# A change to a kernel

A Trainium2 kernel in raw Bass. Each change is traced through the code before it is run; then its result is given, and at the end why.

## The inputs

From the reference program:

~~~python
D_MODEL = 1024
BATCH = 1
SEQ = 512
DEPTH = 1
PLE_DIM = 256
D_MIX = D_MODEL
CONV_CH = D_MIX // 2
CONV_GROUPS = 8
CONV_WIDTH = 31
ATTN_WIDTH = D_MIX - CONV_CH
HEAD_DIM = 64
N_HEADS = ATTN_WIDTH // HEAD_DIM
ROT_DIM = HEAD_DIM // 4
ROPE_THETA = 500000.0
MOBA_BLOCK = 256
MOBA_TOPK = 3
Q_CHUNK = 16
N_GROUPS = 4
EXPERTS_PER_GROUP = 8
N_EXPERTS = N_GROUPS * EXPERTS_PER_GROUP
TOPK_IN_GROUP = 2
D_EXPERT = D_MODEL // 4
IN_COLS = 2 * CONV_CH + 3 * ATTN_WIDTH
EPS = 1e-6
kernel_name = 'hymba_conformer_moba_hmoe_block'
_drawn_inputs = setup_inputs
def setup_inputs(seed: int = 0) -> dict:
    key = jax.random.key(seed)
    ks = jax.random.split(key, 24)
    f32 = jnp.float32
    nrm = lambda k, shape, s: jax.random.normal(k, shape, f32) * s
    L = DEPTH
    return {
        'x': nrm(ks[0], (BATCH, SEQ, D_MODEL), 1.0),
        'p': nrm(ks[1], (DEPTH, BATCH, SEQ, PLE_DIM), 1.0),
        'g_mix': 1.0 + nrm(ks[2], (L, D_MODEL), 0.02),
        'w_in': nrm(ks[3], (L, D_MODEL, IN_COLS), D_MODEL ** -0.5),
        'w_dw': nrm(ks[4], (L, CONV_WIDTH, CONV_CH), CONV_WIDTH ** -0.5),
        'b_dw': nrm(ks[5], (L, CONV_CH), 0.02),
        'conv_ln_g': 1.0 + nrm(ks[6], (L, CONV_CH), 0.02),
        'conv_ln_b': nrm(ks[7], (L, CONV_CH), 0.02),
        'beta_conv': 1.0 + nrm(ks[8], (L, CONV_CH), 0.02),
        'beta_attn': 1.0 + nrm(ks[9], (L, ATTN_WIDTH), 0.02),
        'w_out': nrm(ks[10], (L, D_MIX, D_MODEL), D_MIX ** -0.5),
        'g_ffn': 1.0 + nrm(ks[11], (L, D_MODEL), 0.02),
        'w_group': nrm(ks[12], (L, D_MODEL, N_GROUPS), D_MODEL ** -0.5),
        'b_group': nrm(ks[13], (L, N_GROUPS), 0.01),
        'w_erouter': nrm(ks[14], (L, N_GROUPS, D_MODEL, EXPERTS_PER_GROUP), D_MODEL ** -0.5),
        'b_erouter': nrm(ks[15], (L, N_GROUPS, EXPERTS_PER_GROUP), 0.01),
        'w_gate': nrm(ks[16], (L, N_EXPERTS, D_MODEL, D_EXPERT), D_MODEL ** -0.5),
        'w_up': nrm(ks[17], (L, N_EXPERTS, D_MODEL, D_EXPERT), D_MODEL ** -0.5),
        'w_down': nrm(ks[18], (L, N_EXPERTS, D_EXPERT, D_MODEL), D_EXPERT ** -0.5),
        'g_ple': 1.0 + nrm(ks[19], (L, D_MODEL), 0.02),
        'w_ple_gate': nrm(ks[20], (L, D_MODEL, D_MODEL), D_MODEL ** -0.5),
        'b_ple_gate': nrm(ks[21], (L, D_MODEL), 0.02),
        'w_ple_proj': nrm(ks[22], (L, PLE_DIM, D_MODEL), PLE_DIM ** -0.5),
        'g_final': 1.0 + nrm(ks[23], (D_MODEL,), 0.02),
    }
def setup_inputs(seed=0):
    import zlib
    import numpy as np
    out = dict(_drawn_inputs(seed))
    spreads = {}
    factors = {'conv_ln_g': 10.525,
     'conv_ln_b': 11.102,
     'beta_conv': 11.3,
     'beta_attn': 10.546,
     'b_group': 31.334,
     'b_erouter': 34.079,
     'g_ple': 64.0,
     'b_ple_gate': 64.0,
     'g_final': 8.495,
     'g_ffn': 4.983}
    for name, (base, spread) in spreads.items():
        noise = np.random.default_rng([zlib.crc32(name.encode()), seed]).standard_normal(out[name].shape)
        drawn = base * np.exp(spread * noise) if base else spread * noise
        out[name] = __import__('jax').numpy.asarray(drawn.astype(out[name].dtype))
    for name, factor in factors.items():
        out[name] = (out[name] * factor).astype(out[name].dtype)
    return out
~~~

## The kernel

This version passes the check below. Parts that the changes do not touch are left out, as marked.

~~~python
from contextlib import ExitStack
import concourse.bass as bass
import concourse.mybir as mybir
import numpy as np
F32 = mybir.dt.float32
I32 = mybir.dt.int32
ALU = mybir.AluOpType
ACT = mybir.ActivationFunctionType
AX = mybir.AxisListType
P = 128
D = 1024
S = 512
TT = S // P
DK = D // P
# ... lines 15 to 18 left out
TAPS = 31
EPS = 1e-6
NG, NE, EG = 4, 32, 8
NR = NG + NE
F = 256
FK = F // P
CAP = 64
# ... lines 26 to 31 stand in the diff
C_MASK = 4 * P
# ... lines 33 to 43 stand in the diff
Q_BETA = CM * PM
Q_MIX, Q_FFN, Q_PLE = Q_BETA + CM, Q_BETA + CM + DK, Q_BETA + CM + 2 * DK
Q_RB = Q_BETA + CM + 3 * DK
Q_END = Q_RB + 1
def constants():
    c = np.zeros((P, C_END), np.float32)
    i = np.arange(P)
    c[:, C_ID:C_ID + P] = np.eye(P)
# ... lines 52 to 58 left out
    c[:, C_IOTA:C_IOTA + P] = i[None, :]
    c[:, C_MASK + S - P:C_MASK + S] = np.where(i[None, :] <= i[:, None], 0.0, -FAR)
    inv = np.power(np.float32(THETA), -np.arange(0, ROT, 2, dtype=np.float32) / np.float32(ROT))
    ang = np.arange(S, dtype=np.float32)[:, None] * inv[None, :]
    d = i % DH
    turned = d < ROT
    c[:, C_COS:C_COS + S] = np.where(turned[:, None], np.cos(ang).T[d % (ROT // 2)], 1.0)
# ... lines 66 to 75 stand in the diff
class Banks:
    def __init__(self, full, free):
        self.full, self.free = full, free
        self.place, self.count = {}, [0] * len(full)
    def use(self, name, bank):
        self.count[bank] += 1
        self.place[name] = (bank, self.count[bank])
    def bank(self, name):
# ... lines 84 to 94 left out
def plan_banks(banks):
    for k in range(DK):
# ... lines 97 to 135 left out
    for q in range(2 * TT):
        banks.use(("pgate", q), 4 + q % 4)
def build(nc, x, w_in, w_out, w_r, w_gate, w_up, w_down, w_pg, w_pp, pT, b_pg, g_final, prm, cst, out):
    ctx = ExitStack()
    with ctx:
        def sb(name, shape, dt=F32):
            return ctx.enter_context(nc.sbuf_tensor(name, shape, dt))
# ... lines 143 to 149 stand in the diff
        arena = sb("arena", [P, 14592])
        c = sb("c", [P, C_END])
        ones = sb("ones", [P, P])
        pr = sb("pr", [P, Q_END])
        wr = sb("wr", [P, DK, NR])
        lnr = sb("lnr", [P, S])
        mean_w = sb("mean_w", [P, P])
        sq = sb("sq", [P, 4, TT])
        ss = sb("ss", [P, 4, TT])
        rs = sb("rs", [P, 4, TT])
        gsq = sb("gsq", [P, TT])
        gss = sb("gss", [P, 2, TT])
        grs = sb("grs", [P, 2, TT])
        nmax = sb("nmax", [P, 2, 2])
        psum_p = sb("psum_p", [P, 2, 2])
        pinv = sb("pinv", [P, 2, 2])
# ... lines 166 to 180 stand in the diff
        logT = lnr[0:NR, :]
        mixc = mix[:, 0:CM * S].rearrange("p (m t) -> p m t", m=CM)
        mixa = mix[:, CM * S:2 * CM * S].rearrange("p (m t) -> p m t", m=CM)
        plep = mix[:, :].rearrange("p (t n) -> p t n", t=TT)
        hT = ar(0, DK * S).rearrange("p (k t) -> p k t", k=DK)
        prob = ar(0, 2048).rearrange("p (b h k) -> p b h k", b=2, h=2)
        probT = ar(2048, 2048).rearrange("p (b h k) -> p b h k", b=2, h=2)
        xg = ar(0, 2 * D).rearrange("p (b n) -> p b n", b=2)
        xgT = ar(2048, 2 * D).rearrange("p (b k t) -> p b k t", b=2, k=DK)
        qz = ar(4096, NH * S).rearrange("p (h t) -> p h t", h=NH)
        xn = ar(4096, TT * D).rearrange("p (t k n) -> p t k n", t=TT, k=DK)
        xn_rows = ar(4096, TT * D).rearrange("p (t n) -> p t n", t=TT)
        yb = ar(4096, 2 * D).rearrange("p (b n) -> p b n", b=2)
# ... lines 194 to 196 left out
        kT = ar(8192, CM * S).rearrange("p (m t) -> p m t", m=CM)
        wpp = ar(8192, PK * D).rearrange("p (k n) -> p k n", k=PK)
        vr = ar(10240, TT * CH).rearrange("p (t n) -> p t n", t=TT)
        pTs = ar(10240, PK * S).rearrange("p (k t) -> p k t", k=PK)
        onehot = ar(11264, 2 * TT * P).rearrange("p (j n) -> p j n", j=2 * TT)
        U = S + TAPS - 1
        u = ar(12288, CM * U).rearrange("p (m t) -> p m t", m=CM)
        sqa = ar(12288, CM * S).rearrange("p (m t) -> p m t", m=CM)
# ... lines 205 to 208 left out
        junk0 = mix[:, 0:D]
        junk = ar(12288, D)
        flat = [wring[:, s].rearrange("p a n -> p (a n)") for s in range(2)]
        win = [flat[i // 3][:, (i % 3) * 4096:(i % 3 + 1) * 4096].rearrange("p (k n) -> p k n", k=DK)
# ... lines 213 to 215 left out
        wpg = flat[0][:, 0:DK * D].rearrange("p (k n) -> p k n", k=DK)
        yg = flat[1][:, 0:8 * D].rearrange("p (j n) -> p j n", j=8)
        gfin = flat[1][:, 8 * D:9 * D]
        brow = flat[1][0:1, 9 * D:10 * D]
        sgate = flat[1][:, 10 * D:12 * D].rearrange("p (b n) -> p b n", b=4)
        up_w = [[wring[:, s, a, 0:4096].rearrange("p (w k n) -> p w k n", w=2, k=DK) for a in range(2)]
# ... lines 222 to 224 left out
        pb = [ctx.enter_context(nc.psum_tensor(f"bank{i}", [P, 512], F32)) for i in range(8)]
        banks = Banks([sem(f"bank_full{i}") for i in range(8)], [sem(f"bank_free{i}") for i in range(8)])
        plan_banks(banks)
        def bk(name):
            return pb[banks.bank(name)]
        def filled(ins, name):
            ins.then_inc(banks.full[banks.bank(name)], 1)
        def emptied(ins, name):
            ins.then_inc(banks.free[banks.bank(name)], 1)
# ... lines 234 to 239 left out
        pg_loaded = sem("pg_loaded")
# ... lines 241 to 262 left out
        rstep = sem("rstep")
        exp_in = sem("exp_in")
        exp_out = sem("exp_out")
        chosen = sem("chosen")
        list_in = sem("list_in")
        list_ready = sem("list_ready")
        list_full = sem("list_full")
# ... lines 270 to 277 stand in the diff
        up_done = sem("up_done")
        sil_ready = sem("sil_ready")
        hid_ready = sem("hid_ready")
        hidT_full = sem("hidT_full")
        hidT_ready = sem("hidT_ready")
        down_done = [sem(f"down_done{s}") for s in range(2)]
        ya_ready, yd_ready = sem("ya_ready"), sem("yd_ready")
        y_stored = [sem(f"y_stored{s}") for s in range(2)]
        yg_loaded = [sem(f"yg_loaded{t}") for t in range(TT)]
# ... lines 287 to 290 left out
        def wait(eng, s, v):
            if not isinstance(v, int) or v > 0:
                eng.wait_ge(s, v)
        def expert_rounds(eng, one_round, between):
            one_round(0, True)
            eng.wait_ge(rounds_ready, 1)
            n = eng.value_load(rounds[0:1, 0:1], min_val=1, max_val=S // CAP)
            with eng.If(n > 1):
                with eng.Fori(1, n) as r:
                    between(r)
                    one_round(r, False)
            return n
        def expert_pairs(eng, r, first, pair):
            if first:
                for s in range(2):
                    pair(s, s, s, 0, False)
            with eng.Fori(1 if first else 0, PAIRS // 2 - 1) as i:
                for s in range(2):
                    pair(r * PAIRS + 2 * i + s, 2 * i + s, s, r * (PAIRS // 2) + i, False)
            for s in range(2):
                pair(r * PAIRS + PAIRS - 2 + s, PAIRS - 2 + s, s, r * (PAIRS // 2) + PAIRS // 2 - 1, s == 1)
        block = ctx.enter_context(nc.Block())
        @block.sync
        def _(sp):
            for t in range(TT):
                sp.dma_start(xs[:, t, :], x[t * P:(t + 1) * P, :]).then_inc(x_loaded[t], 16)
            w_in_k = w_in.rearrange("(p k) n -> p k n", k=DK)
            for i in range(5):
                sp.dma_start(win[i], w_in_k[:, :, i * 512:(i + 1) * 512]).then_inc(win_loaded[i], 16)
            sp.dma_start(woc, w_out[0:CH, :].rearrange("(m p) n -> p m n", p=P)).then_inc(woc_loaded, 16)
            def load_up(s, e):
                for a in range(2):
                    for w, src in enumerate((w_gate, w_up)):
                        sp.dma_start(up_w[s][a][:, w],
                                     src[bass.ds(e + a, 1)].rearrange("e (p k) n -> p (e k) n", k=DK)
                                     ).then_inc(up_loaded[s][a], 16)
            def load_down(s, e):
                for a in range(2):
                    sp.dma_start(dn_w[s][a],
                                 w_down[bass.ds(e + a, 1)].rearrange("e (p k) n -> p (e k) n", k=FK)
                                 ).then_inc(dn_loaded[s][a], 16)
            banks.wait_full(sp, ("raw", 3))
            load_up(0, 0)
            load_down(0, 0)
            banks.wait_full(sp, ("raw", 7))
            sp.dma_start(woa, w_out[CH:2 * CH, :].rearrange("(m p) n -> p m n", p=P)).then_inc(woa_loaded, 16)
            banks.wait_full(sp, ("attn", CM - 1))
            sp.dma_start(wpp, w_pp.rearrange("(p k) n -> p k n", k=PK)).then_inc(ple_loaded, 16)
            sp.dma_start(pTs, pT.rearrange("(p k) n -> p k n", k=PK)).then_inc(ple_loaded, 16)
# ... lines 340 to 371 stand in the diff
                sp.wait_ge(o_ready, t + 1)
                sp.dma_start(out[t * P:(t + 1) * P, :], xn_rows[:, t, :]).then_inc(out_stored, 16)
            sp.wait_ge(out_stored, 16 * TT)
        @block.gpsimd
        def _(pool):
            qz_h = qz.rearrange("p (m h) t -> p m h t", h=2)
            banks.wait_full(pool, ("x", DK - 1))
# ... lines 379 to 383 left out
            for j in range(2 * CM):
# ... lines 385 to 388 left out
                pool.tensor_tensor(qraw[:, b, :], qraw[:, b, :], c[:, C_COS:C_COS + S], ALU.mult).then_inc(qcos_done, 1)
                pool.wait_ge(qcos_done, j + 1)
                banks.wait_emptied(pool, ("rot", j))
                if j < CM:
                    for hh in range(2):
# ... lines 394 to 396 left out
                        pool.tensor_tensor(qz[rows, 2 * j + hh, :], qraw[rows, b, :], qsin[rows, b, :],
                                           ALU.add).then_inc(rope_done, 1)
                else:
                    pool.tensor_tensor(kT[:, j - CM, :], qraw[:, b, :], qsin[:, b, :], ALU.add).then_inc(rope_done, 1)
            pool.wait_ge(rope_done, 3 * CM)
            for m in range(CM):
                pool.wait_ge(osq_ready, m + 1)
                pool.tensor_scalar(mixc[:, m, :], mixc[:, m, :], pr[:, m * PM + TAPS + 3:m * PM + TAPS + 4],
                                   None, ALU.mult).then_inc(mixc_ready, 1)
            for t in range(TT):
# ... lines 407 to 443 stand in the diff
            act.dma_start(c[:, C_MASK:C_END], cst[:, C_MASK:C_END]).then_inc(const_loaded, 16)
            act.dma_start(pr[:], prm).then_inc(prm_loaded, 16)
            act.dma_start(wr[:], w_r.rearrange("(p k) n -> p k n", k=DK)).then_inc(prm_loaded, 16)
            eps = c[:, C_EPS:C_EPS + 1]
            def mean_root(which, t, unused):
                act.activation(unused, xs[:, t, :], ACT.Square, accum_out=sq[:, which, t:t + 1]).then_inc(root_ready, 1)
                act.wait_ge(root_ready, 2 * (which * TT + t) + 1)
                act.activation(ss[:, which, t:t + 1], sq[:, which, t:t + 1], ACT.Sqrt, scale=1.0 / D, bias=eps).then_inc(root_ready, 1)
# ... lines 452 to 456 left out
            for k in range(1, DK, 2):
# ... lines 458 to 535 left out
            act.activation(rt[:, 0, :, 0:NG], rt[:, 0, :, 0:NG], ACT.Exp).then_inc(exp_out, 1)
            act.wait_ge(exp_in, 2)
            act.activation(sm[:, 6, :], sm[:, 6, :], ACT.Exp).then_inc(exp_out, 1)
            for q in range(2 * TT):
                ple_out(q)
            def pair(n, g, s, h, last):
                act.wait_ge(up_done, n + 1)
                wait(act, hid_ready, n - 1)
                act.activation(sil[:, s, :], pb[2 + s][:, 0:F], ACT.Silu).then_inc(sil_ready, 1)
                act.wait_ge(hidT_full, n + 1)
# ... lines 546 to 552 stand in the diff
                act.wait_ge(x2_ready, 2 * (t + 1))
                mean_root(2, t, junk)
            for q in range(2 * TT):
                banks.wait_full(act, ("pgate", q))
                if q >= 4:
                    act.wait_ge(x3_ready, 2 * (q - 3))
                emptied(act.activation(sgate[:, q % 4, :], bk(("pgate", q))[:], ACT.Sigmoid), ("pgate", q))
# ... lines 560 to 563 left out
        def _(dve):
# ... lines 565 to 572 left out
            def permuted(ap):
                return ap.rearrange("p (n k) -> p k n", k=DK)
# ... lines 575 to 577 left out
            def normal_rows(which, t):
                inverse(which, t)
                dve.tensor_scalar(xn[:, t], permuted(xs[:, t, :]), rs[:, which, t:t + 1], None, ALU.mult).then_inc(xn_ready, 1)
# ... lines 581 to 583 left out
            for k in range(0, DK, 2):
                banks.wait_full(dve, ("x", k))
                emptied(dve.tensor_scalar(hT[:, k, :], bk(("x", k))[:], pr[:, Q_MIX + k:Q_MIX + k + 1], None, ALU.mult), ("x", k))
            taps = [0]
            def glu(m):
# ... lines 589 to 592 left out
                emptied(dve.tensor_tensor(u[:, m, TAPS - 1:U], bk(("val", m))[:], sg[:, m, :], ALU.mult), ("val", m))
            def tap(m, j):
                for mm in (m, m + 1):
                    w = pr[:, mm * PM + j:mm * PM + j + 1]
                    if j == 0:
                        ins = dve.tensor_scalar(mixc[:, mm, :], u[:, mm, 0:S], w, pr[:, mm * PM + TAPS:mm * PM + TAPS + 1],
                                                ALU.mult, ALU.add)
                    else:
                        dve.wait_ge(tap_done, taps[0] - 1)
                        ins = dve.scalar_tensor_tensor(out=mixc[:, mm, :], in0=u[:, mm, j:j + S], scalar=w,
                                                       in1=mixc[:, mm, :], op0=ALU.mult, op1=ALU.add)
                    ins.then_inc(tap_done, 1)
                    taps[0] += 1
            def turn(j):
# ... lines 607 to 609 left out
                emptied(dve.tensor_tensor(qsin[:, j % 2, :], bk(("rot", j))[:], c[:, C_SIN:C_SIN + S], ALU.mult), ("rot", j))
# ... lines 611 to 636 left out
            for m in range(CM):
                dve.tensor_tensor(mixc[:, m, :], mixc[:, m, :], lnr[:], ALU.mult).then_inc(z_ready, 1)
# ... lines 639 to 649 left out
            def normalise(u_):
# ... lines 651 to 655 left out
                for hh in range(2):
                    dve.tensor_scalar(prob[:, b, hh, 0:n], prob[:, b, hh, 0:n], pinv[:, b, hh:hh + 1], None,
                                      ALU.mult).then_inc(prob_ready, 1)
            def attn_out(m):
                dve.wait_ge(sqa_ready, m + 1)
                emptied(dve.tensor_scalar(mixa[:, m, :], bk(("attn", m))[:], pr[:, Q_BETA + m:Q_BETA + m + 1], None,
                                          ALU.mult), ("attn", m))
# ... lines 663 to 677 left out
            def add_scaled(name, w, t, half):
                cols = xs[:, t, half * 512:(half + 1) * 512]
                emptied(dve.scalar_tensor_tensor(out=cols, in0=bk(name)[:], scalar=grs[:, w, t:t + 1], in1=cols,
                                                 op0=ALU.mult, op1=ALU.add), name)
                banks.wait_emptied(dve, name)
            def columns_out(kind, t, gains):
                for kh in range(2):
                    name = (kind, t, kh)
                    banks.wait_full(dve, name)
                    emptied(dve.tensor_tensor(
                        hT[:, 4 * kh:4 * kh + 4, t * P:(t + 1) * P], bk(name)[:].rearrange("p (k n) -> p k n", k=4),
                        pr[:, gains + 4 * kh:gains + 4 * kh + 4].rearrange("p (k n) -> p k n", n=1).broadcast_to([P, 4, P]),
                        ALU.mult), name)
            for q in range(2 * TT):
                t, half = q // 2, q % 2
                banks.wait_full(dve, ("outc", q))
                add_scaled(("outc", q), 0, t, half)
                banks.wait_full(dve, ("outa", q))
                add_scaled(("outa", q), 1, t, half)
                if half == 0 and t >= 1:
                    normal_rows(1, t - 1)
                if half == 1 and t >= 2:
# ... lines 700 to 704 left out
            def step(ins):
                n[0] += 1
                ins.then_inc(rstep, 1)
                dve.wait_ge(rstep, n[0])
            def wide(ap, k):
                return ap.rearrange("p (t n) -> p t n", n=1).broadcast_to([P, TT, k])
            def table(col, k):
                return c[:, col:col + k].rearrange("p (a n) -> p a n", a=1).broadcast_to([P, TT, k])
            def first_hot(out_ap, in_ap, top, scratch, weights, k):
                step(dve.tensor_tensor(scratch, in_ap, wide(top, k), ALU.is_equal))
                step(dve.tensor_tensor(scratch, scratch, table(weights, k), ALU.mult))
                step(dve.tensor_reduce(sm[:, 0, :], scratch, AX.X, ALU.max))
                step(dve.tensor_tensor(out_ap, scratch, wide(sm[:, 0, :], k), ALU.is_equal))
# ... lines 718 to 721 left out
            step(dve.tensor_reduce(sm[:, 1, :], grp, AX.X, ALU.max))
            dve.tensor_tensor(rt[:, 0, :, 0:NG], grp, wide(sm[:, 1, :], NG), ALU.subtract).then_inc(exp_in, 1)
            first_hot(rt[:, 1, :, 0:NG], grp, sm[:, 1, :], rt[:, 2, :, 0:NG], C_GRP, NG)
            step(dve.tensor_scalar(rt[:, 2, :, 0:NG], rt[:, 1, :, 0:NG], -1.0, FAR, ALU.add, ALU.mult))
            for t in range(TT):
                ins = dve.tensor_tensor(
                    rt[:, 3, t, :].rearrange("p (g e) -> p g e", g=NG), lg[:, t, NG:NR].rearrange("p (g e) -> p g e", g=NG),
                    rt[:, 2, t, 0:NG].rearrange("p (g e) -> p g e", e=1).broadcast_to([P, NG, EG]), ALU.add)
            step(ins)
            step(dve.tensor_reduce(sm[:, 2, :], rt[:, 3], AX.X, ALU.max))
            first_hot(hot[:, 0], rt[:, 3], sm[:, 2, :], rt[:, 4], C_RANK, NE)
            step(dve.tensor_scalar(rt[:, 4], hot[:, 0], -FAR, None, ALU.mult))
            step(dve.tensor_tensor(rt[:, 5], rt[:, 3], rt[:, 4], ALU.add))
            step(dve.tensor_reduce(sm[:, 3, :], rt[:, 5], AX.X, ALU.max))
            first_hot(hot[:, 1], rt[:, 5], sm[:, 3, :], rt[:, 4], C_RANK, NE)
# ... lines 737 to 754 stand in the diff
                if k == 0:
                    step(ins)
                else:
# ... lines 758 to 767 stand in the diff
            step(dve.tensor_scalar(over[:, 0:7], c[:, C_THR:C_THR + 7], cmax[:, 0:1], None, ALU.is_lt))
            step(dve.tensor_reduce(cmax[:, 1:2], over[:, 0:7], AX.X, ALU.add))
            dve.tensor_scalar(rounds[:], cmax[:, 1:2], 1.0, None, ALU.add).then_inc(rounds_ready, 1)
            def list_inputs(step):
                for k in range(2):
                    step(dve.tensor_scalar(sm[:, 16, :], sm[:, 12 + k, :], 0.0, None, ALU.is_lt))
                    step(dve.tensor_scalar(sm[:, 17, :], sm[:, 12 + k, :], float(CAP), None, ALU.is_ge))
                    step(dve.tensor_tensor(sm[:, 16, :], sm[:, 16, :], sm[:, 17, :], ALU.add))
                    step(dve.scalar_tensor_tensor(out=sm[:, 18, :], in0=sm[:, 10 + k, :], scalar=float(CAP),
                                                  in1=sm[:, 12 + k, :], op0=ALU.mult, op1=ALU.add))
                    step(dve.scalar_tensor_tensor(out=slot[:, :, k], in0=sm[:, 16, :], scalar=4.0 * S, in1=sm[:, 18, :],
                                                  op0=ALU.mult, op1=ALU.add))
                dve.tensor_tensor(
# ... lines 781 to 789 stand in the diff
            step(dve.tensor_tensor(sm[:, 4, :], sm[:, 4, :], sm[:, 5, :], ALU.mult))
            step(dve.reciprocal(sm[:, 20, :], sm[:, 4, :]))
            step(dve.tensor_tensor(sm[:, 21, :], sm[:, 20, :], sm[:, 6, :], ALU.mult))
            def x_out(n_, s):
                dve.wait_ge(xgT_full, n_ + 1)
                wait(dve, up_done, n_ - 1)
                for kh in range(2):
                    dve.tensor_tensor(
                        xgT[:, s, 4 * kh:4 * kh + 4, :], pb[kh][:].rearrange("p (k n) -> p k n", k=4),
                        pr[:, Q_FFN + 4 * kh:Q_FFN + 4 * kh + 4].rearrange("p (k n) -> p k n", n=1).broadcast_to([P, 4, P]),
                        ALU.mult).then_inc(xgT_ready, 1)
            def pair(n_, g, s, h, last):
                dve.wait_ge(sil_ready, n_ + 1)
                wait(dve, hidT_full, n_ - 1)
                dve.tensor_tensor(hid[:, s], sil[:, s, :].rearrange("p (n k) -> p k n", k=FK),
                                  pb[2 + s][:, F:2 * F].rearrange("p (n k) -> p k n", k=FK), ALU.mult).then_inc(hid_ready, 1)
# ... lines 806 to 812 stand in the diff
                expert_pairs(dve, r, first, pair)
            nb = n[0]
            def between(r):
                for k in range(2):
                    dve.tensor_scalar(sm[:, 12 + k, :], sm[:, 12 + k, :], -float(CAP), None, ALU.add).then_inc(rstep, 1)
                base = nb + (r - 1) * 12
                m = [2]
                dve.wait_ge(rstep, base + 2)
                def rs_step(ins):
                    m[0] += 1
                    ins.then_inc(rstep, 1)
# ... lines 824 to 834 stand in the diff
                    dve.wait_ge(x2_ready, 2 * t + k + 1)
            for t in range(TT + 1):
                if t < TT:
                    normal_rows(2, t)
                if t >= 1:
                    columns_out("h3", t - 1, Q_PLE)
            x3 = 0
            for q in range(2 * TT):
                t, half = q // 2, q % 2
                name = ("pgate", q)
                cols = slice(half * 512, (half + 1) * 512)
                banks.wait_emptied(dve, name)
                dve.tensor_tensor(sgate[:, q % 4, :], sgate[:, q % 4, :], plep[:, t, cols], ALU.mult).then_inc(x3_ready, 1)
                x3 += 1
                dve.wait_ge(x3_ready, x3)
                dve.tensor_tensor(xs[:, t, cols], xs[:, t, cols], sgate[:, q % 4, :], ALU.add).then_inc(x3_ready, 1)
                x3 += 1
            dve.wait_ge(last_loaded, 32)
            for t in range(TT):
                inverse(3, t)
                dve.scalar_tensor_tensor(out=xn_rows[:, t, :], in0=xs[:, t, :], scalar=rs[:, 3, t:t + 1], in1=gfin,
                                         op0=ALU.mult, op1=ALU.mult).then_inc(o_ready, 1)
        @block.tensor
        def _(pe):
            pe.wait_ge(const_loaded, 32)
            pe.wait_ge(xn_ready, TT)
            for k in range(DK):
# ... lines 862 to 864 left out
            for k in range(DK):
                banks.wait_emptied(pe, ("x", k))
            def project(name, chunk, m):
                banks.wait_free(pe, name)
                for k in range(DK):
                    ins = pe.matmul(bk(name)[:], win[chunk][:, k, m * P:(m + 1) * P], hT[:, k, :],
                                    start=(k == 0), stop=(k == DK - 1))
# ... lines 872 to 899 left out
            def values(t):
                banks.wait_free(pe, ("v", t))
                for k in range(DK):
                    ins = pe.matmul(bk(("v", t))[:], hT[:, k, t * P:(t + 1) * P], win[4][:, k, :],
                                    start=(k == 0), stop=(k == DK - 1))
# ... lines 905 to 963 left out
            def out_part(name, t, half, src, w):
                banks.wait_free(pe, name)
                for m in range(CM):
                    ins = pe.matmul(bk(name)[:], src[:, m, t * P:(t + 1) * P], w[:, m, half * 512:(half + 1) * 512],
                                    start=(m == 0), stop=(m == CM - 1))
                filled(ins, name)
            def turn_rows(kind, t, first):
                pe.wait_ge(xn_ready, first + t + 1)
# ... lines 972 to 981 left out
            for q in range(2 * TT):
                t, half = q // 2, q % 2
                out_part(("outc", q), t, half, mixc, woc)
                out_part(("outa", q), t, half, mixa, woa)
                if half == 1 and t >= 1:
# ... lines 987 to 992 left out
            for k in range(DK):
                ins = pe.matmul(bk("logitT")[0:NR, :], wr[:, k, :], hT[:, k, :], start=(k == 0), stop=(k == DK - 1))
            filled(ins, "logitT")
            def ple(q):
                t, half = q // 2, q % 2
                banks.wait_free(pe, ("ple", q))
                for k in range(PK):
                    ins = pe.matmul(bk(("ple", q))[:], pTs[:, k, t * P:(t + 1) * P], wpp[:, k, half * 512:(half + 1) * 512],
# ... lines 1001 to 1013 left out
            for t in range(TT):
                for j in range(t + 1):
                    ins = pe.matmul(bk("rank")[:, t * NE:(t + 1) * NE], ones[:] if j < t else c[:, C_UP:C_UP + P],
                                    rt[:, 6, j, :], start=(j == 0), stop=(j == t))
            filled(ins, "rank")
            banks.wait_free(pe, "count")
            for t in range(TT):
                ins = pe.matmul(bk("count")[:, 0:NE], ones[:], rt[:, 6, t, :], start=(t == 0), stop=(t == TT - 1))
            filled(ins, "count")
            for q in range(4, 2 * TT):
# ... lines 1024 to 1030 stand in the diff
            token_list(pb[0]).then_inc(list_full, 1)
            def turn_tokens(n, s, h):
                if isinstance(n, int) and n == 0:
                    pe.wait_ge(list_ready, 1)
                else:
                    pe.wait_ge(xgT_ready, 2 * n)
                pe.wait_ge(gathered[s], 16 * h + 16)
                for k in range(DK):
                    ins = pe.transpose(pb[k // 4][:, k % 4 * P:(k % 4 + 1) * P], xg[:, s, k * P:(k + 1) * P], ident)
                ins.then_inc(xgT_full, 1)
            def pair(n, g, s, h, last):
                pe.wait_ge(xgT_ready, 2 * (n + 1))
                wait(pe, hid_ready, n - 1)
                for a in range(2):
                    pe.wait_ge(up_loaded[s][a], 32 * h + 32)
                for k in range(DK):
                    for a in range(2):
                        ins = pe.matmul(pb[2 + s][a * CAP:(a + 1) * CAP, :], xgT[:, s, k, a * CAP:(a + 1) * CAP],
                                        up_w[s][a][:, :, k, :], start=(k == 0), stop=(k == DK - 1))
                ins.then_inc(up_done, 1)
                if not last:
                    turn_tokens(n + 1, 1 - s, h + s)
                pe.wait_ge(hid_ready, n + 1)
                wait(pe, hidT_ready, n - 1)
                for k in range(FK):
                    ins = pe.transpose(pb[4 + s][:, k * P:(k + 1) * P], hid[:, s, k, :], ident)
                ins.then_inc(hidT_full, 1)
                pe.wait_ge(hidT_ready, n + 1)
                wait(pe, ya_ready, n)
                wait(pe, yd_ready, n)
                for a in range(2):
                    pe.wait_ge(dn_loaded[s][a], 16 * h + 16)
                for half in range(2):
                    for k in range(FK):
                        for a in range(2):
                            ins = pe.matmul(pb[6 + half][a * CAP:(a + 1) * CAP, :], hidT[:, s, k, a * CAP:(a + 1) * CAP],
                                            dn_w[s][a][:, k, half * 512:(half + 1) * 512], start=(k == 0), stop=(k == FK - 1))
                ins.then_inc(down_done[s], 1)
            def one_round(r, first):
                if first:
# ... lines 1071 to 1073 left out
                turn_tokens(r * PAIRS, 0, r * (PAIRS // 2))
                expert_pairs(pe, r, first, pair)
            def between(r):
                pe.wait_ge(list_in, r + 1)
                pe.wait_ge(xgT_ready, 2 * PAIRS * r)
                token_list(pb[0]).then_inc(list_full, 1)
                pe.wait_ge(list_ready, r + 1)
            total = expert_rounds(pe, one_round, between)
            pe.wait_ge(ya_ready, total * PAIRS)
            pe.wait_ge(yd_ready, total * PAIRS)
            def gate(q):
                t, half = q // 2, q % 2
                name = ("pgate", q)
                banks.wait_free(pe, name)
                for k in range(DK):
                    pe.matmul(bk(name)[:], hT[:, k, t * P:(t + 1) * P], wpg[:, k, half * 512:(half + 1) * 512],
                              start=(k == 0), stop=False)
                filled(pe.matmul(bk(name)[:], ones[0:1, :], brow[:, half * 512:(half + 1) * 512], start=False, stop=True), name)
            for t in range(TT + 1):
                if t < TT:
                    turn_rows("h3", t, 2 * TT)
                if t == 0:
                    pe.wait_ge(pg_loaded, 16 * DK // 2)
# ... lines 1097 to 1103 left out
def kernel(x, p, g_mix, w_in, w_dw, b_dw, conv_ln_g, conv_ln_b, beta_conv, beta_attn, w_out, g_ffn, w_group, b_group,
# ... lines 1105 to 1107 left out
    a = np.asarray
    by_channel = np.concatenate([a(w_dw)[0].T, a(b_dw)[0][:, None], a(conv_ln_g)[0][:, None], a(conv_ln_b)[0][:, None],
                                 a(beta_conv)[0][:, None]], axis=1).reshape(CM, P, PM)
    router_bias = np.concatenate([a(b_group)[0], a(b_erouter)[0].reshape(NE), np.zeros(P - NR, np.float32)])
    prm = np.concatenate([by_channel.transpose(1, 0, 2).reshape(P, CM * PM), a(beta_attn)[0].reshape(CM, P).T,
                          a(g_mix)[0].reshape(P, DK), a(g_ffn)[0].reshape(P, DK), a(g_ple)[0].reshape(P, DK),
# ... lines 1114 to 1127 left out
~~~

## The check

Each version is built for the chip and then run in the instruction-level simulator with its race detector on. The run must end, and the outputs must be finite and agree with the reference within bounds. A version can fail by a data race, a semaphore race, a deadlock, NaN or inf, wrong values, a read of memory that it has not written, or a refusal by the build. The simulator fills memory that was never written with NaN and refuses most reads of bytes that still belong to an earlier tile.

## Change 1, to the kernel above

~~~diff
--- before.py
+++ after.py
@@ -26,6 +26,7 @@
 PAIRS = NE // 2
 PD = 256
 PK = PD // P
+NOWHERE = 4 * S
 FAR = 3.0e38
 ROT, THETA = 16, 500000.0
 C_ID, C_UP, C_ROT, C_IOTA = 0, P, 2 * P, 3 * P
@@ -33,11 +34,11 @@
 C_COS = C_MASK + S
 C_SIN = C_COS + S
 C_RANK = C_SIN + S
-C_EXP = C_RANK + NE
-C_PAR = C_EXP + NE
+C_PAR = C_RANK + NE
 C_GRP = C_PAR + NE
 C_TOK = C_GRP + NG
-C_THR = C_TOK + TT
+C_ROW = C_TOK + TT
+C_THR = C_ROW + 2 * TT
 C_EPS = C_THR + 7
 C_END = C_EPS + 1
 PM = TAPS + 4
@@ -66,10 +67,11 @@
     c[:, C_SIN:C_SIN + S] = np.where(turned[:, None], np.sin(ang).T[d % (ROT // 2)], 0.0)
     e = np.arange(NE)
     c[:, C_RANK:C_RANK + NE] = NE - e
-    c[:, C_EXP:C_EXP + NE] = e
     c[:, C_PAR:C_PAR + NE] = e % 2
     c[:, C_GRP:C_GRP + NG] = NG - np.arange(NG)
     c[:, C_TOK:C_TOK + TT] = i[:, None] + P * np.arange(TT)[None, :]
+    tok = i[:, None] + P * np.arange(TT)[None, :]
+    c[:, C_ROW:C_ROW + 2 * TT] = (NOWHERE - tok[:, :, None] - S * np.arange(2)[None, None, :]).reshape(P, 2 * TT)
     c[:, C_THR:C_THR + 7] = CAP * np.arange(1, 8)
     c[:, C_EPS] = EPS
     return c
@@ -143,7 +145,7 @@
         def sem(name):
             return ctx.enter_context(nc.semaphore(name))
         rows_d = nc.dram_tensor("rows_d", [S, D], F32).ap()
-        y_d = nc.dram_tensor("y_d", [NE * S, D], F32).ap()
+        y_d = nc.dram_tensor("y_d", [2 * S, D], F32).ap()
         xs = sb("xs", [P, TT, D])
         mix = sb("mix", [P, 2 * CM * S])
         wring = sb("wring", [P, 2, 2, 3 * 2048])
@@ -166,15 +168,16 @@
         lg = sb("lg", [P, TT, NR])
         rt = sb("rt", [P, 8, TT, NE])
         hot = sb("hot", [P, 2, TT, NE])
-        tokhot = sb("tokhot", [P, TT, 2, PAIRS])
+        pairhot = sb("pairhot", [P, 2 * TT, PAIRS])
+        numhot = sb("numhot", [P, 2 * TT, 2, PAIRS])
         sm = sb("sm", [P, 24, TT])
         slot = sb("slot", [P, TT, 2])
         cmax = sb("cmax", [P, 2])
         over = sb("over", [P, 8])
         rounds = sb("rounds", [P, 1], I32)
-        rowid = sb("rowid", [P, TT, 2], I32)
-        tlist = sb("tlist", [P, PAIRS], I32)
+        tlist = sb("tlist", [P, 2, PAIRS], I32)
         tcur = sb("tcur", [P, 2], I32)
+        ycur = sb("ycur", [P, 2], I32)
         def ar(lo, n):
             return arena[:, lo:lo + n]
         ident = c[:, C_ID:C_ID + P]
@@ -270,8 +273,10 @@
         rounds_ready = sem("rounds_ready")
         up_loaded = [[sem(f"up_loaded{s}{a}") for a in range(2)] for s in range(2)]
         dn_loaded = [[sem(f"dn_loaded{s}{a}") for a in range(2)] for s in range(2)]
+        sp_go = sem("sp_go")
         pool_go = sem("pool_go")
         tcur_ready = sem("tcur_ready")
+        ycur_ready = sem("ycur_ready")
         gathered = [sem(f"gathered{s}") for s in range(2)]
         xgT_full = sem("xgT_full")
         xgT_ready = sem("xgT_ready")
@@ -340,32 +345,39 @@
             banks.wait_full(sp, ("outa", 2 * TT - 1))
             load_up(1, 2)
             load_down(1, 2)
-            def store(n, r, e, s):
-                sp.wait_ge(ya_ready, n + 1)
-                sp.wait_ge(yd_ready, n + 1)
-                y_e = y_d.rearrange("(e r c) n -> e r c n", e=NE, c=CAP)
-                for a in range(2):
-                    sp.dma_start(y_e[bass.ds(e + a, 1), bass.ds(r, 1)].rearrange("e r c n -> (e r c) n"),
-                                 yb[a * CAP:(a + 1) * CAP, s, :]).then_inc(y_stored[s], 16)
             def one_round(r, first):
                 half = PAIRS // 2
                 if not first:
                     for s in range(2):
                         sp.wait_ge(up_done, r * PAIRS + s - 1)
+                        sp.sem_inc(sp_go, 1)
                         load_up(s, 2 * s)
                         sp.wait_ge(down_done[s], r * half)
+                        sp.sem_inc(sp_go, 1)
                         load_down(s, 2 * s)
                 with sp.Fori(1, half) as i:
                     for s in range(2):
                         n = r * PAIRS + 2 * i + s
                         sp.wait_ge(up_done, n - 1)
+                        sp.sem_inc(sp_go, 1)
                         load_up(s, 4 * i + 2 * s)
                         sp.wait_ge(down_done[s], r * half + i)
+                        sp.sem_inc(sp_go, 1)
                         load_down(s, 4 * i + 2 * s)
-                        store(n - 2, r, 4 * i + 2 * s - 4, s)
-                for s in range(2):
-                    store(r * PAIRS + PAIRS - 2 + s, r, NE - 4 + 2 * s, s)
-            expert_rounds(sp, one_round, lambda r: None)
+            n = expert_rounds(sp, one_round, lambda r: None)
+            sp.wait_ge(down_done[0], n * (PAIRS // 2))
+            sp.sem_inc(sp_go, 1)
+            pg = w_pg.rearrange("(p k) n -> p k n", k=DK)
+            for k in range(0, DK, 2):
+                sp.dma_start(wpg[:, k:k + 2, :], pg[:, k:k + 2, :]).then_inc(pg_loaded, 16)
+            sp.wait_ge(down_done[1], n * (PAIRS // 2))
+            sp.sem_inc(sp_go, 1)
+            for s in range(2):
+                sp.wait_ge(y_stored[s], n * (8 * PAIRS))
+                sp.sem_inc(sp_go, 1)
+            y_rows = y_d.rearrange("(k t p) n -> p t k n", k=2, p=P)
+            for t in range(TT):
+                sp.dma_start(yg[:, 2 * t:2 * t + 2, :], y_rows[:, t]).then_inc(yg_loaded[t], 16)
             sp.dma_start(gfin, g_final.partition_broadcast(P)).then_inc(last_loaded, 16)
             sp.dma_start(brow, b_pg).then_inc(last_loaded, 16)
             for t in range(TT):
@@ -407,37 +419,42 @@
                 pool.wait_ge(xn_ready, TT + t + 1)
                 pool.dma_start(rows_d[t * P:(t + 1) * P, :], xn_rows[:, t, :]).then_inc(rows_stored, 16)
             pool.wait_ge(rows_stored, 16 * TT)
-            def gather(n, g, s, h, last):
+            def gather(n, g, s, h):
                 wait(pool, xgT_full, n - 1)
                 pool.sem_inc(pool_go, 1)
                 wait(pool, gathered[s], 16 * h)
                 pool.sem_inc(pool_go, 1)
-                pool.tensor_copy(tcur[:, s:s + 1], tlist[:, bass.ds(g, 1)]).then_inc(tcur_ready, 1)
+                pool.tensor_copy(tcur[:, s:s + 1], tlist[:, 0, bass.ds(g, 1)]).then_inc(tcur_ready, 1)
                 pool.wait_ge(tcur_ready, n + 1)
                 pool.sem_inc(pool_go, 1)
                 pool.indirect_dma_start(xg[:, s, :], None, rows_d,
                                         bass.IndirectOffsetOnAxis(ap=tcur[:, s:s + 1], axis=0)
                                         ).then_inc(gathered[s], 16)
+            def scatter(n, g, s, h):
+                pool.wait_ge(ya_ready, n + 1)
+                pool.sem_inc(pool_go, 1)
+                pool.wait_ge(yd_ready, n + 1)
+                pool.sem_inc(pool_go, 1)
+                wait(pool, y_stored[s], 16 * h)
+                pool.sem_inc(pool_go, 1)
+                pool.tensor_copy(ycur[:, s:s + 1], tlist[:, 1, bass.ds(g, 1)]).then_inc(ycur_ready, 1)
+                pool.wait_ge(ycur_ready, n + 1)
+                pool.sem_inc(pool_go, 1)
+                pool.indirect_dma_start(y_d, bass.IndirectOffsetOnAxis(ap=ycur[:, s:s + 1], axis=0), yb[:, s, :], None,
+                                        bounds_check=2 * S - 1, oob_is_err=False).then_inc(y_stored[s], 16)
             def one_round(r, first):
                 pool.wait_ge(list_ready, r + 1)
                 pool.sem_inc(pool_go, 1)
-                expert_pairs(pool, r, first, gather)
-            n = expert_rounds(pool, one_round, lambda r: None)
-            pool.wait_ge(down_done[0], n * (PAIRS // 2))
-            pool.sem_inc(pool_go, 1)
-            pg = w_pg.rearrange("(p k) n -> p k n", k=DK)
-            for k in range(0, DK, 2):
-                pool.dma_start(wpg[:, k:k + 2, :], pg[:, k:k + 2, :]).then_inc(pg_loaded, 16)
-            for s in range(2):
-                pool.wait_ge(y_stored[s], n * (16 * PAIRS))
-                pool.sem_inc(pool_go, 1)
-            pool.wait_ge(down_done[1], n * (PAIRS // 2))
-            pool.sem_inc(pool_go, 1)
-            for t in range(TT):
-                for k in range(2):
-                    pool.indirect_dma_start(yg[:, 2 * t + k, :], None, y_d,
-                                            bass.IndirectOffsetOnAxis(ap=rowid[:, t, k:k + 1], axis=0)
-                                            ).then_inc(yg_loaded[t], 16)
+                half = PAIRS // 2
+                for s in range(2):
+                    gather(r * PAIRS + s, s, s, r * half)
+                with pool.Fori(1, half) as i:
+                    for s in range(2):
+                        gather(r * PAIRS + 2 * i + s, 2 * i + s, s, r * half + i)
+                        scatter(r * PAIRS + 2 * i + s - 2, 2 * i + s - 2, s, r * half + i - 1)
+                for s in range(2):
+                    scatter(r * PAIRS + PAIRS - 2 + s, PAIRS - 2 + s, s, r * half + half - 1)
+            expert_rounds(pool, one_round, lambda r: None)
         @block.scalar
         def _(act):
             act.dma_start(c[:, 0:C_MASK], cst[:, 0:C_MASK]).then_inc(const_loaded, 16)
@@ -546,7 +563,7 @@
                 wait(act, down_done[s], h)
                 act.activation(hidT[:, s], pb[4 + s][:, 0:F].rearrange("p (k t) -> p k t", k=FK), ACT.Copy).then_inc(hidT_ready, 1)
                 act.wait_ge(down_done[s], h + 1)
-                wait(act, y_stored[s], 32 * h)
+                wait(act, y_stored[s], 16 * h)
                 act.activation(yb[:, s, 0:512], pb[6][:], ACT.Copy).then_inc(ya_ready, 1)
             expert_rounds(act, lambda r, first: expert_pairs(act, r, first, pair), lambda r: None)
             for t in range(TT):
@@ -737,18 +754,18 @@
             dve.tensor_tensor(rt[:, 6], hot[:, 0], hot[:, 1], ALU.add).then_inc(chosen, 1)
             dve.tensor_tensor(sm[:, 6, :], sm[:, 3, :], sm[:, 2, :], ALU.subtract).then_inc(exp_in, 1)
             for k in range(2):
-                dve.tensor_tensor(rt[:, 4], hot[:, k], table(C_EXP, NE), ALU.mult).then_inc(rstep, 1)
+                step(dve.tensor_tensor(rt[:, 5], hot[:, k], table(C_PAR, NE), ALU.mult))
+                dve.tensor_reduce(sm[:, 10 + k, :], rt[:, 5], AX.X, ALU.add).then_inc(rstep, 1)
                 n[0] += 1
-                step(dve.tensor_tensor(rt[:, 5], hot[:, k], table(C_PAR, NE), ALU.mult))
-                dve.tensor_reduce(sm[:, 8 + k, :], rt[:, 4], AX.X, ALU.add).then_inc(rstep, 1)
-                dve.tensor_reduce(sm[:, 10 + k, :], rt[:, 5], AX.X, ALU.add).then_inc(rstep, 1)
-                n[0] += 2
                 for t in range(TT):
-                    ins = dve.tensor_reduce(tokhot[:, t, k, :], hot[:, k, t, :].rearrange("p (g e) -> p g e", e=2), AX.X, ALU.add)
+                    ins = dve.tensor_reduce(pairhot[:, 2 * t + k, :], hot[:, k, t, :].rearrange("p (g e) -> p g e", e=2), AX.X, ALU.add)
                 step(ins)
-            step(dve.tensor_tensor(
-                tokhot[:].rearrange("p t k g -> p t (k g)"), tokhot[:].rearrange("p t k g -> p t (k g)"),
-                wide(c[:, C_TOK:C_TOK + TT], 2 * PAIRS), ALU.mult))
+            for k in range(2):
+                dve.tensor_tensor(numhot[:, k::2, 0, :], pairhot[:, k::2, :], wide(c[:, C_TOK:C_TOK + TT], PAIRS),
+                                  ALU.mult).then_inc(rstep, 1)
+                n[0] += 1
+            step(dve.tensor_tensor(numhot[:, :, 1, :], pairhot[:], c[:, C_ROW:C_ROW + 2 * TT].rearrange("p (j n) -> p j n", n=1)
+                                   .broadcast_to([P, 2 * TT, PAIRS]), ALU.mult))
             banks.wait_full(dve, "rank")
             for k in range(2):
                 ins = dve.tensor_tensor(rt[:, 4 + k], hot[:, k], bk("rank")[:, 0:TT * NE].rearrange("p (t n) -> p t n", t=TT), ALU.mult)
@@ -758,10 +775,6 @@
                     emptied(ins, "rank")
                     banks.wait_emptied(dve, "rank")
                 step(dve.tensor_reduce(sm[:, 12 + k, :], rt[:, 4 + k], AX.X, ALU.add))
-            for k in range(2):
-                step(dve.scalar_tensor_tensor(out=sm[:, 14 + k, :], in0=sm[:, 8 + k, :], scalar=float(S), in1=sm[:, 12 + k, :],
-                                              op0=ALU.mult, op1=ALU.add))
-                step(dve.tensor_copy(rowid[:, :, k], sm[:, 14 + k, :]))
             banks.wait_full(dve, "count")
             emptied(dve.tensor_reduce(cmax[:, 0:1], bk("count")[:, 0:NE], AX.X, ALU.max), "count")
             banks.wait_emptied(dve, "count")
@@ -781,9 +794,13 @@
                     onehot, c[:, C_IOTA:C_IOTA + P].rearrange("p (a n) -> p a n", a=1).broadcast_to([P, 2 * TT, P]),
                     slot[:].rearrange("p t k -> p (t k)").rearrange("p (j n) -> p j n", n=1).broadcast_to([P, 2 * TT, P]),
                     ALU.is_equal).then_inc(list_in, 1)
+            def list_out():
+                dve.tensor_copy(tlist[:, 0, :], pb[0][:, 0:PAIRS])
+                dve.tensor_scalar(tlist[:, 1, :], pb[0][:, PAIRS:2 * PAIRS], -1.0, float(NOWHERE), ALU.mult,
+                                  ALU.add).then_inc(list_ready, 1)
             list_inputs(step)
             dve.wait_ge(list_full, 1)
-            dve.tensor_copy(tlist[:], pb[0][:, 0:PAIRS]).then_inc(list_ready, 1)
+            list_out()
             dve.wait_ge(exp_out, 2)
             step(dve.tensor_reduce(sm[:, 4, :], rt[:, 0, :, 0:NG], AX.X, ALU.add))
             step(dve.tensor_scalar(sm[:, 5, :], sm[:, 6, :], 1.0, None, ALU.add))
@@ -806,7 +823,7 @@
                 if not last:
                     x_out(n_ + 1, 1 - s)
                 dve.wait_ge(down_done[s], h + 1)
-                wait(dve, y_stored[s], 32 * h)
+                wait(dve, y_stored[s], 16 * h)
                 dve.tensor_copy(yb[:, s, 512:D], pb[7][:]).then_inc(yd_ready, 1)
             def one_round(r, first):
                 x_out(r * PAIRS, 0)
@@ -824,11 +841,11 @@
                     dve.wait_ge(rstep, base + m[0])
                 list_inputs(rs_step)
                 dve.wait_ge(list_full, r + 1)
-                dve.wait_ge(tcur_ready, r * PAIRS)
-                dve.tensor_copy(tlist[:], pb[0][:, 0:PAIRS]).then_inc(list_ready, 1)
+                dve.wait_ge(ycur_ready, r * PAIRS)
+                list_out()
             expert_rounds(dve, one_round, between)
             for t in range(TT):
-                dve.wait_ge(yg_loaded[t], 32)
+                dve.wait_ge(yg_loaded[t], 16)
                 for k in range(2):
                     dve.scalar_tensor_tensor(out=xs[:, t, :], in0=yg[:, 2 * t + k, :], scalar=sm[:, 20 + k, t:t + 1],
                                              in1=xs[:, t, :], op0=ALU.mult, op1=ALU.add).then_inc(x2_ready, 1)
@@ -1024,7 +1041,7 @@
                 ple(q)
             def token_list(bank):
                 for j in range(2 * TT):
-                    ins = pe.matmul(bank[:, 0:PAIRS], onehot[:, j, :], tokhot[:, j // 2, j % 2, :],
+                    ins = pe.matmul(bank[:, 0:2 * PAIRS], onehot[:, j, :], numhot[:, j].rearrange("p a g -> p (a g)"),
                                     start=(j == 0), stop=(j == 2 * TT - 1))
                 return ins
             pe.wait_ge(list_in, 1)
~~~

### Trace

1. The hunks, in order.
- Constants: `NOWHERE = 4 * S` = 2048. `C_EXP` (32 columns) goes and `C_ROW` (8 columns) comes, so `C_END` becomes 2136.
- `constants()`: fills `C_ROW` with 2048 - tok - 512k.
- `y_d`: shrinks from 16384 to 1024 rows.
- Buffers: `tokhot` and `rowid` go; `pairhot`, `numhot` and `ycur` come; `tlist` becomes [P, 2, 16].
- Semaphores: `sp_go` and `ycur_ready`.
- SP: loses the y stores; gains the `wpg` loads and plain `yg` loads.
- Pool: gains indirect scatters of `yb` into `y_d`; loses the `wpg` loads and `yg` gathers.
- ACT and DVE: the `y_stored` wait goes from 32h to 16h.
- DVE: builds `pairhot` and `numhot`; `list_out` writes both list halves; the `yg_loaded` wait falls to 16.
- PE: `token_list` writes 32 columns of `pb[0]`.

2. Space, in 4-byte words per partition. The large tiles are 4096 + 4096 + 24576 + 14592 = 47360. `c` 2136, `ones` 128, `pr` 169, `wr` 288, `lnr` 512 and `mean_w` 128 bring it to 50721. The square and root tiles (48), `gsq`/`gss`/`grs` (20) and the softmax tiles (12) give 50801. `lg` 144, `rt` 1024, `hot` 256, `pairhot` 128, `numhot` 256, `sm` 96 and `slot` 8 give 52713. `cmax`, `over` and `rounds` add 11, `tlist` 32, `tcur` and `ycur` 4: 52760 words, or 211040 bytes. The Trainium skill puts usable SBUF at about 208 KiB. That leaves about 1,800 bytes, enough even for modest padding of the small tiles.

3. Is the row arithmetic right? The one-hot matmul puts 2048 - tok - 512k in a filled slot and 0 in an empty one. `list_out` computes -v + 2048: row tok + 512k when filled, 2048 when empty. With `bounds_check=2 * S - 1` and `oob_is_err=False`, 2048 exceeds 1023, so an empty slot is outside the bound without being an error. The reshape index in `C_ROW` is 2t + k, matching `pairhot[:, 2 * t + k, :]`. Token 5, k=1 holds 1531 and returns 517 = 512 + 5. All values are small integers multiplied by 0 or 1.

4. Who writes `numhot` before PE reads it? `numhot[:, k::2, 0, :]` covers the even j for k=0 and the odd j for k=1. Each operand is [128, 4, 16], and the second plane is written for all j. The two plain writes increment `rstep` and raise `n[0]`; the final `step` waits for the total. Only then does `list_inputs` run and increment `list_in`, which PE awaits. `pairhot` is complete after `step(ins)` in each k, with the earlier reductions ahead of it in DVE's strict FIFO. `sm[:, 10 + k]` is counted in `rstep` too. Every byte is written first.

5. Does the changed step count upset `between`? `nb = n[0]` is taken from the Python counter. Each later round adds 2 + 10 = 12, agreeing with `(r - 1) * 12`. `rt[:, 5]` at k=1 is rewritten after a `step` that counted the previous reduction. No reused scratch is left exposed.

6. `list_out` has two DVE instructions, the first without an increment. `list_ready` rides on the second. ScalarE, VectorE and GpSimdE queues are strict FIFO by the Trainium skill, and the increment fires on completion of the later instruction. PE touches `pb[0]` again only after `list_ready`, so both PSUM reads precede the next write. The outputs are int32 in SBUF, with one PSUM input each: legal. In round r, `ycur_ready >= r * PAIRS` means all 16 scatter copies per earlier round are done. The gather copies precede those on Pool and were themselves waited on through `tcur_ready`, so both planes may be overwritten.

7. Can the Pool order hang? First trips: gather(0), gather(1), then i=1: gather(2) waits `xgT_full >= 1`, then scatter(0) waits for `ya_ready` and `yd_ready` of 1. Pair 0 needs only gather(1) for its lookahead, so it finishes. gather(3) waits for 2, met by pair 0's lookahead. scatter(1) needs pair 1, whose lookahead needs gather(2), already issued.
Middle, i=4: gather(8) waits for 7 transposes, scatter(6) needs pair 6; pair 6 looks ahead to gather(7), issued in the previous trip.
Last, i=7: gather(14), scatter(12), gather(15), scatter(13), then scatter(14) and scatter(15). Pair 14 needs gather(15), issued. No cycle appears. DVE's `ycur_ready` wait in `between` needs only the outputs of pairs that DVE has already completed.

8. `yb` reuse. For slot s, scatter number h waits `y_stored[s] >= 16 * h`; ACT and DVE wait for the same before writing `yb`. At pair 2, s=0, h=1: 16, the completion of scatter(0). `ycur[:, s]` is rewritten only after that same wait, so the DMA no longer needs the old indices. One DMA per slot is in flight, so the skill's warning about shared counts does not bite. The SP total is 8 scatters x 16 = 128 per round, equal to `8 * PAIRS`.

9. May two scatters collide in `y_d`? scatter(0) and scatter(1) use different semaphores, so both may be in flight with nothing ordering them. The Trainium skill demands unique destination indices within a DMA and orders nothing between DMAs. Each real (token, k) is assigned to one slot in one round; slots outside the current 64 are moved beyond the iota range by 4·S. Real rows are therefore distinct within and across scatters, and repeated 2048 values lie outside the bound. The bytes are disjoint. A detector that charged each indirect write with all of `y_d` would see an overlap; how it marks an indirect destination is not shown, so this remains a risk rather than a finding.

10. Are all rows of `y_d` written before being read? Both choices of all 512 tokens give 1024 distinct rows over the rounds. SP waits for both `y_stored` totals, then loads `y_rows[:, t]`, whose row is k·512 + t·128 + p, into `yg[:, 2t + k]`. Its shape is [128, 2, 1024] on both sides. One DMA gives 16, the new DVE wait. The final combine reads the same `yg[:, 2 * t + k, :]`.

11. Moved weight loads. `wpg` occupies the first half of the ring, and `down_done[0]` at n·8 shows its last PE reader finished. Four loads give 64 on `pg_loaded`, PE's `16 * DK // 2`. `yg`, `gfin` and `brow` occupy the other half, after `down_done[1]`. The last `yb` scatter precedes the `yg` loads, hence precedes DVE's rewriting of the `xn` region that overlaps `yb`. SP's removed store waits guarded `yb`; that guard now sits in Pool.

12. Weighing: no certain fault stands. The riskiest new access is the pair of overlapping-in-time scatters to `y_d`; the distinct rows made by `C_ROW` and the skip at `bounds_check=2 * S - 1` close it at byte level, with ACT's and DVE's own waits for `y_stored[s]` of `16 * h` guarding each source slot. The forecast is a pass, with the detector's granularity on indirect writes as the main doubt, which would appear as a data race.

Verdict before the run: it passes the check (chance of passing: 73 in 100).

### Result

The version passed the check.

## Why change 1 passed

A near version deadlocked:

~~~text
DeadlockException: Deadlock detected!
simulate(): machine quiescent with 19 timeline(s) still parked — deadlock:
  core 0 I-1108: parked on SemWait { wait: SyncWait { sync_type: semaphore, id: 191, ant_name: Some("x2_ready"), wait_mode: sem_ge_imm, wait_value: Some(2), wait_reg: None }, receive_overhead_ns: 8 }
  core 0 I-2098: parked on SemWait { wait: SyncWait { sync_type: semaphore, id: 187, ant_name: Some("yg_loaded0"), wait_mode: sem_ge_imm, wait_value: Some(32), wait_reg: None }, receive_overhead_ns: 7 }
[cut]
~~~

From that version to this one:

~~~diff
--- before.py
+++ after.py
@@ -274,4 +274,5 @@
         up_loaded = [[sem(f"up_loaded{s}{a}") for a in range(2)] for s in range(2)]
         dn_loaded = [[sem(f"dn_loaded{s}{a}") for a in range(2)] for s in range(2)]
+        sp_go = sem("sp_go")
         pool_go = sem("pool_go")
         tcur_ready = sem("tcur_ready")
@@ -350,6 +351,8 @@
                     for s in range(2):
                         sp.wait_ge(up_done, r * PAIRS + s - 1)
+                        sp.sem_inc(sp_go, 1)
                         load_up(s, 2 * s)
                         sp.wait_ge(down_done[s], r * half)
+                        sp.sem_inc(sp_go, 1)
                         load_down(s, 2 * s)
                 with sp.Fori(1, half) as i:
@@ -357,15 +360,20 @@
                         n = r * PAIRS + 2 * i + s
                         sp.wait_ge(up_done, n - 1)
+                        sp.sem_inc(sp_go, 1)
                         load_up(s, 4 * i + 2 * s)
                         sp.wait_ge(down_done[s], r * half + i)
+                        sp.sem_inc(sp_go, 1)
                         load_down(s, 4 * i + 2 * s)
             n = expert_rounds(sp, one_round, lambda r: None)
             sp.wait_ge(down_done[0], n * (PAIRS // 2))
+            sp.sem_inc(sp_go, 1)
             pg = w_pg.rearrange("(p k) n -> p k n", k=DK)
             for k in range(0, DK, 2):
                 sp.dma_start(wpg[:, k:k + 2, :], pg[:, k:k + 2, :]).then_inc(pg_loaded, 16)
             sp.wait_ge(down_done[1], n * (PAIRS // 2))
+            sp.sem_inc(sp_go, 1)
             for s in range(2):
                 sp.wait_ge(y_stored[s], n * (8 * PAIRS))
+                sp.sem_inc(sp_go, 1)
             y_rows = y_d.rearrange("(k t p) n -> p t k n", k=2, p=P)
             for t in range(TT):
@@ -838,5 +846,5 @@
             expert_rounds(dve, one_round, between)
             for t in range(TT):
-                dve.wait_ge(yg_loaded[t], 32)
+                dve.wait_ge(yg_loaded[t], 16)
                 for k in range(2):
                     dve.scalar_tensor_tensor(out=xs[:, t, :], in0=yg[:, 2 * t + k, :], scalar=sm[:, 20 + k, t:t + 1],
~~~

The place most easily broken is the count on `yg_loaded[t]`. The old Pool code issued two indirect gathers per `t`, one for each `k`, and each added 16, so DVE waited for 32. Now SP issues one `sp.dma_start(yg[:, 2 * t:2 * t + 2, :], y_rows[:, t]).then_inc(yg_loaded[t], 16)`, and nothing else printed raises that semaphore. The line that keeps it right is `dve.wait_ge(yg_loaded[t], 16)`.

The near version has the same single load but kept 32. Its message names this directly: I-2098 is parked on `yg_loaded0` for 32, a value that 16 never reaches. I-1108, parked on `x2_ready` for 2, fits ACT's `act.wait_ge(x2_ready, 2 * (t + 1))` at t=0, because DVE raises `x2_ready` only past its own wait.

The deciding rule comes from the code and the message: a wait must not ask for more than the remaining DMAs add. The skill's DMA page agrees that one completed DMA here adds its 16. The `sp_go` increments also differ, but nothing in the printed part of the message points to them, and what they do alone is not run.

The trace in hindsight. The forecast was right. Step 10 decided it: "One DMA gives 16, the new DVE wait", exactly the count the near version missed.

Recounted: `C_END` 2136, 52760 words, 211040 bytes, about 1,800 left, 12 steps per later round, 128 per slot per round, 64 on `pg_loaded`.

Step 9 left open how the detector marks indirect destinations; the pass settles that doubt for this simulator, not for the chip. The trace lists `sp_go` but never tests why it is there.

To carry over. When a change replaces several DMAs that raise one semaphore by fewer, larger ones, recount the increments per use and match every wait on that semaphore to the new total.
